# A change to a kernel

A Trainium2 kernel in raw Bass. Each change is traced through the code before it is run; then its result is given, and at the end why.

## The inputs

From the reference program:

~~~python
D_MODEL = 1024
BATCH = 1
SEQ = 1024
DEPTH = 1
DSWA_PATTERNS = ((128, 1), (512, 4), (2048, 16))
DSWA_GROUPS = 3
DSWA_HEADS = 4
DSWA_HEAD_DIM = 64
DSWA_BLOCK = 128
CONV_CH = 256
CONV_WIDTH = 31
GLA_HEADS = 4
GLA_DK = 64
GLA_DV = 128
GLA_GATE_RANK = 16
GLA_TAU = 16.0
GLA_CHUNK = 64
SB_HEADS = 4
SB_HEAD_DIM = 64
SB_BLOCK = 128
N_BRANCH = 4
D_FF = 4 * D_MODEL
NORM_EPS = 1e-6
A_QK = DSWA_GROUPS * DSWA_HEADS * DSWA_HEAD_DIM
A_OUT = DSWA_HEADS * DSWA_HEAD_DIM
C_QK = GLA_HEADS * GLA_DK
C_V = GLA_HEADS * GLA_DV
D_W = SB_HEADS * SB_HEAD_DIM
IN_SPLITS = (A_QK, A_QK, A_QK, 2 * CONV_CH, C_QK, C_QK, C_V, C_V, GLA_GATE_RANK, D_W, D_W, D_W, N_BRANCH * D_MODEL)
IN_WIDTH = sum(IN_SPLITS)
kernel_name = "hybrid_gated_parallel_mixer_block"
_drawn_inputs = setup_inputs
def setup_inputs(seed: int = 0) -> dict:
    key = jax.random.key(seed)
    ks = jax.random.split(key, 26)
    L, D = DEPTH, D_MODEL
    def nrm(k, shape, scale):
        return jax.random.normal(k, shape, jnp.float32) * scale
    def gain(k, shape):
        return 1.0 + nrm(k, shape, 0.05)
    return {
        "x": nrm(ks[0], (BATCH, SEQ, D), 1.0),
        "c": nrm(ks[1], (BATCH, D), 1.0),
        "w_ada": nrm(ks[2], (L, D, 6 * D), 0.5 * D ** -0.5),
        "b_ada": nrm(ks[3], (L, 6 * D), 0.02),
        "g_mix": gain(ks[4], (L, D)),
        "w_in": nrm(ks[5], (L, D, IN_WIDTH), D ** -0.5),
        "q_gain": gain(ks[6], (L, DSWA_HEAD_DIM)),
        "k_gain": gain(ks[7], (L, DSWA_HEAD_DIM)),
        "conv_w": nrm(ks[8], (L, CONV_WIDTH, CONV_CH), CONV_WIDTH ** -0.5),
        "conv_b": nrm(ks[9], (L, CONV_CH), 0.02),
        "conv_ln_g": gain(ks[10], (L, CONV_CH)),
        "conv_ln_b": nrm(ks[11], (L, CONV_CH), 0.02),
        "gla_w_gate": nrm(ks[12], (L, GLA_GATE_RANK, C_QK), GLA_GATE_RANK ** -0.5),
        "gla_b_gate": nrm(ks[13], (L, C_QK), 0.1),
        "gla_o_gain": gain(ks[14], (L, GLA_DV)),
        "w_br_a": nrm(ks[15], (L, A_OUT, D), A_OUT ** -0.5),
        "w_br_b": nrm(ks[16], (L, CONV_CH, D), CONV_CH ** -0.5),
        "w_br_c": nrm(ks[17], (L, C_V, D), C_V ** -0.5),
        "w_br_d": nrm(ks[18], (L, D_W, D), D_W ** -0.5),
        "w_out": nrm(ks[19], (L, D, D), D ** -0.5),
        "g_mlp": gain(ks[20], (L, D)),
        "w_up": nrm(ks[21], (L, D, D_FF), D ** -0.5),
        "w_down": nrm(ks[22], (L, D_FF, D), D_FF ** -0.5),
    }
def setup_inputs(seed=0):
    import zlib
    import numpy as np
    out = dict(_drawn_inputs(seed))
    spreads = {}
    factors = {'q_gain': 8.0,
     'k_gain': 8.0,
     'conv_b': 8.0,
     'conv_ln_g': 5.552,
     'conv_ln_b': 27.231,
     'gla_b_gate': 4.487,
     'gla_o_gain': 5.514}
    for name, (base, spread) in spreads.items():
        noise = np.random.default_rng([zlib.crc32(name.encode()), seed]).standard_normal(out[name].shape)
        drawn = base * np.exp(spread * noise) if base else spread * noise
        out[name] = __import__('jax').numpy.asarray(drawn.astype(out[name].dtype))
    for name, factor in factors.items():
        out[name] = (out[name] * factor).astype(out[name].dtype)
    return out
~~~

## The kernel

This version passes the check below. Parts that the changes do not touch are left out, as marked.

~~~python
from contextlib import ExitStack
import concourse.bass as bass
from concourse import mybir
F32 = mybir.dt.float32
F32R = mybir.dt.float32r
U8 = mybir.dt.uint8
I32 = mybir.dt.int32
ACT = mybir.ActivationFunctionType
ALU = mybir.AluOpType
AX = mybir.AxisListType
P = 128
D = 1024
S = 1024
KT = D // P
HALF = 512
# ... lines 16 to 18 left out
A_TILES = 6
# ... lines 20 to 23 left out
R_AQ, R_AK, R_AV, R_CONV, R_CQ, R_CK, R_CV, R_CR, R_DQ, R_DK, R_DV, R_LOW = 0, 6, 12, 18, 22, 24, 26, 30, 34, 36, 38, 40
PROJ_ROWS = 40 * P + RANK
# ... lines 26 to 28 left out
V_BADA, V_GMIX, V_GMLP, V_CB, V_LNG, V_LNB, V_BG, V_OG, V_QG, V_KG, V_C = 0, 48, 56, 64, 66, 68, 70, 72, 73, 74, 75
# ... lines 30 to 34 left out
def sems(nc, ctx, *names):
    Kernel.in_use += [nc.alloc_semaphore(n) for n in names]
    return Kernel.in_use[-len(names):]
# ... lines 38 to 41 left out
def feature_tiles(ap):
    return ap.rearrange("(t p) c -> p t c", p=P)
# ... lines 44 to 48 left out
class Dense:
    SLOTS = 4
    def __init__(self, nc, k, ctx, w_in):
# ... lines 52 to 60 left out
        self.hi_ready, self.lo_ready, self.done, self.copied = (
            nc.alloc_semaphore(f"dn_{s}") for s in ("hi_ready", "lo_ready", "done", "copied"))
# ... lines 63 to 70 left out
        self.first_gate = len(self.tiles) - len(gates)
# ... lines 72 to 78 left out
    def at(self, own, extra, j):
        s, width = self.slot(j), self.tiles[j][1]
        return own[:, s, :, 0:width] if s < 2 else extra[:, s - 2, :, 0:width]
# ... lines 82 to 87 left out
    def load(self, sp, j):
        column, width, row = self.tiles[j]
# ... lines 90 to 114 left out
    def store(self, sp, j, h):
        column, width, row = self.tiles[j]
# ... lines 117 to 155 left out
    def finish(self, sp, tiles):
        for h in range(NH):
            sp.wait_ge(self.stored[h], 16 * (tiles - self.early))
CONV_CH = 256
CONV_WIDTH = 31
def stage_front(nc, k, dense, x, c, w_ada, b_ada, g_mix, g_mlp, conv_w, conv_b, ln_g, ln_b, b_gate, o_gain, q_gain, k_gain):
# ... lines 162 to 174 left out
    with ExitStack() as ctx:
# ... lines 176 to 182 left out
        def at(name, offset, shape, dt=F32):
            return nc.alloc_sbuf_tensor_at(name, shape, dt, offset=base + offset)
# ... lines 185 to 298 left out
        def _(act):
# ... lines 300 to 351 left out
            for j in range(2 * C, N_TILES):
# ... lines 353 to 359 left out
                if j == VAR_AFTER:
                    act.wait_ge(var_done, 1)
                    nc.scalar.activation(rinv[:, :], ps_stat.rearrange("p h c -> p (h c)"), ACT.Ln, scale=1.0 / CONV_CH,
                                         bias=k.eps[:, 0:1]).then_inc(logged, 1)
# ... lines 364 to 435 left out
        def _(dve):
# ... lines 437 to 442 left out
            def chain(n, first=0, last=KT):
# ... lines 444 to 452 left out
                for kt in range(first, last):
# ... lines 454 to 456 left out
                    if kt == 0:
                        ins = nc.vector.tensor_scalar(total, part, ck, None, ALU.mult)
                    else:
                        dve.wait_ge(ada_step, n * KT + kt)
                        ins = nc.vector.scalar_tensor_tensor(out=total, in0=part, scalar=ck, in1=total, op0=ALU.mult, op1=ALU.add)
# ... lines 462 to 480 left out
            def tap(j):
                for c in range(C):
                    if j == 0:
                        ins = nc.vector.tensor_scalar(acc[:, c, :], padded[:, c, 0:S], k.taps[:, c, 0:1],
                                                      k.cols[:, V_CB + c:V_CB + c + 1], ALU.mult, ALU.add)
                    else:
                        dve.wait_ge(tapped, C * (j - 1) + c + 1)
                        ins = nc.vector.scalar_tensor_tensor(out=acc[:, c, :], in0=padded[:, c, j:j + S], scalar=k.taps[:, c, j:j + 1],
# ... lines 489 to 540 left out
            for c in range(C):
                nc.vector.scalar_tensor_tensor(out=centred[:, c, :], in0=ps_stat.rearrange("p h c -> p (h c)"), scalar=-1.0 / CONV_CH,
                                               in1=acc[:, c, :], op0=ALU.mult, op1=ALU.add).then_inc(centred_ready, 1)
# ... lines 544 to 548 left out
            for c in range(C):
                dve.wait_ge(normed, c + 1)
                nc.vector.tensor_scalar(centred[:, c, :], acc[:, c, :], k.cols[:, V_LNG + c:V_LNG + c + 1],
                                        k.cols[:, V_LNB + c:V_LNB + c + 1], ALU.mult, ALU.add).then_inc(scaled, 1)
# ... lines 553 to 555 left out
def split_product(nc, out, w_hi, w_lo, x_hi, x_lo, first=True, last=True, reopened=False):
# ... lines 557 to 563 left out
BF = 2
NB = D_FF // (BF * P)
TT = S // P
def stage_close(nc, k, dense, w_br, x, w_out, w_up, w_down, out):
# ... lines 568 to 575 left out
    with ExitStack() as ctx:
        def at(name, kb, shape, dt=F32):
            return nc.alloc_sbuf_tensor_at(name, shape, dt, offset=k.h_base + kb * 1024)
# ... lines 579 to 608 left out
        square = at("tl_square", 32, [P, BF, NH, HALF])
# ... lines 610 to 614 left out
        y_in = sems(nc, ctx, *(f"mg_y_in{t}" for t in range(Y_TILES)))
        b_in = sems(nc, ctx, "mg_b_in0", "mg_b_in1")
        g_in = sems(nc, ctx, *(f"mg_in{t}" for t in range(LOGIT_RING)))
        (y_hi_ready, y_lo_ready, b_hi_ready, b_lo_ready, y_done, gate_ready, gated, used) = sems(
            nc, ctx, "mg_y_hi_ready", "mg_y_lo_ready", "mg_b_hi_ready", "mg_b_lo_ready", "mg_y_done", "mg_gate_ready", "mg_gated", "mg_used")
        raw_in = sems(nc, ctx, "tl_raw_in0", "tl_raw_in1")
        rest_in = sems(nc, ctx, *(f"tl_raw_row_in{t}" for t in range(REST, KT)))
        x_in = sems(nc, ctx, *(f"tl_x_in{t}" for t in range(TT)))
        unit_in = sems(nc, ctx, *(f"tl_unit_in{i}" for i in range(len(unit))))
        (diag_ready, gain_done, gain_ready, scaled, hi_ready, lo_ready, mj_hi_ready, mj_lo_ready, out_done, evicted, squared, logged, rooted, normed,
         turned, weighted, shifted, h_hi_ready, h_lo_ready, t_step, t_hi_ready, t_lo_ready, unit_scaled, unit_summed, slot_hi_ready, slot_lo_ready,
         up_done, taken, combined, relu_ready, square_ready, u_hi_ready, u_lo_ready, down_done, summed, out_stored) = sems(
# ... lines 627 to 647 left out
        def row(rows, t):
# ... lines 649 to 705 left out
        def _(sp):
# ... lines 707 to 722 left out
            def load_logits(m):
# ... lines 724 to 729 left out
                for h in range(NH):
                    sp.wait_ge(dense.stored[h], 16 * (dense.first_gate + m - dense.early + 1))
# ... lines 732 to 736 left out
            def load_unit(kind, b, key):
                u = unit_of(kind, b, key)
                if kind == "down":
                    row, column = (b * BF + key[1]) * P, key[0] * HALF
# ... lines 741 to 825 left out
        def _(act):
# ... lines 827 to 837 left out
            def split(t):
# ... lines 839 to 842 left out
                nc.scalar.activation(row(row_hi, t), raw_at(t), ACT.Copy).then_inc(hi_ready, 1)
# ... lines 844 to 866 left out
            def norm(tt):
# ... lines 868 to 872 left out
                nc.scalar.activation(rinv[:, tt:tt + 1], ss[:, tt:tt + 1], ACT.Ln, scale=1.0 / D, bias=k.eps[:, 0:1]).then_inc(logged, 1)
# ... lines 874 to 880 left out
            def relu(b, f, h):
# ... lines 882 to 890 left out
                nc.scalar.activation(square[:, f, h, :], bank(2 * f + h), ACT.Relu).then_inc(relu_ready, 1)
# ... lines 892 to 896 left out
            def high_hidden(b, q):
# ... lines 898 to 901 left out
                nc.scalar.activation(hidden_at(u_hi, b)[:, f, h * HALF:(h + 1) * HALF], square[:, f, h, :], ACT.Copy).then_inc(u_hi_ready, 1)
# ... lines 903 to 996 left out
        def _(pe):
# ... lines 998 to 1017 left out
            def out_tile(tt, c, t0, t1):
                slot = tt % 2
                for t in range(t0, t1):
                    cols = slice(c * HALF, (c + 1) * HALF)
                    last = split_product(nc, pair(slot)[:, c, :], mj_hi[:, slot, t:t + 1, :], mj_lo[:, slot, t:t + 1, :],
                                         row(row_hi, t)[:, cols].unsqueeze(1), row(row_lo, t)[:, cols].unsqueeze(1),
                                         first=(t == 0), last=(t == KT - 1))
# ... lines 1025 to 1033 left out
            def plain(f, kh, h, b):
# ... lines 1035 to 1041 left out
                return split_product(nc, bank(2 * f + h), slot_hi[slot(j)], slot_lo[slot(j)], tokens_of(h_hi, h, kh), tokens_of(h_lo, h, kh),
                                     first=(kh == 0), last=(kh == 1))
# ... lines 1044 to 1133 left out
        def _(dve):
            def merge(m):
# ... lines 1136 to 1142 left out
                else:
# ... lines 1144 to 1146 left out
                    nc.vector.tensor_tensor(merged[:, n], merged[:, n], g, ALU.add).then_inc(used, 1)
# ... lines 1148 to 1150 left out
            def low_row(t):
                dve.wait_ge(hi_ready, t + 1)
                nc.vector.tensor_tensor(row(row_lo, t), raw_at(t), row(row_hi, t).bitcast(F32), ALU.subtract).then_inc(lo_ready, 1)
# ... lines 1154 to 1160 left out
            def sum_units(b, n):
# ... lines 1162 to 1164 left out
                if n == 1:
# ... lines 1166 to 1169 left out
                    nc.vector.tensor_tensor(s1[:, :, :], a21[:, :, :], a22[:, :, :], ALU.add).then_inc(unit_summed, 1)
# ... lines 1171 to 1195 left out
            def evict(tt):
                dve.wait_ge(x_in[tt], 16)
                for c in range(NH):
                    cols = slice(c * HALF, (c + 1) * HALF)
                    dve.wait_ge(out_done, NH * tt + c + 1)
                    nc.vector.tensor_tensor(x1[:, tt, cols], x1[:, tt, cols], pair(tt % 2)[:, c, :], ALU.add).then_inc(evicted, 1)
# ... lines 1202 to 1204 left out
            def modulate(tt):
# ... lines 1206 to 1209 left out
                nc.vector.tensor_tensor(full, full, k.mod[:, M_SH2:M_SH2 + KT].unsqueeze(2).to_broadcast([P, KT, P]), ALU.add).then_inc(shifted, 1)
# ... lines 1211 to 1213 left out
            def difference(n):
# ... lines 1215 to 1228 left out
                elif n == 3:
                    nc.vector.tensor_tensor(t1, t1, t2, ALU.add).then_inc(t_step, 1)
                elif n == 4:
                    nc.vector.tensor_tensor(t2, high(22), t1, ALU.subtract).then_inc(t_step, 1)
                elif n == 5:
                    nc.vector.tensor_tensor(t2, t2, low(22), ALU.add).then_inc(t_step, 1)
# ... lines 1235 to 1240 left out
                else:
                    nc.vector.tensor_tensor(t4, t4, low(21), ALU.add).then_inc(t_step, 1)
# ... lines 1243 to 1245 left out
            def combine(b, n):
                u2 = first_product[:, :]
                if n == 1:
                    dve.wait_ge(up_done, up_count(b, P6))
                    dve.wait_ge(taken, b - PLAIN + 1)
                    nc.vector.tensor_tensor(u2, u2, bank(1), ALU.add).then_inc(combined, 1)
                elif n == 2:
# ... lines 1253 to 1255 left out
                    nc.vector.tensor_tensor(square[:, 1, 1, :], u2, bank(3), ALU.add).then_inc(combined, 1)
                elif n == 3:
                    dve.wait_ge(combined, combined_count(b, 2))
                    nc.vector.tensor_tensor(square[:, 1, 1, :], square[:, 1, 1, :], bank(2), ALU.add).then_inc(combined, 1)
                elif n == 4:
                    dve.wait_ge(up_done, up_count(b, P3))
                    nc.vector.tensor_tensor(square[:, 0, 1, :], u2, bank(2), ALU.add).then_inc(combined, 1)
                else:
                    dve.wait_ge(up_done, up_count(b, P4))
                    nc.vector.tensor_tensor(square[:, 1, 0, :], u2, bank(3), ALU.add).then_inc(combined, 1)
# ... lines 1266 to 1269 left out
            def square_relu(b, f, h):
                n = QUADS.index((f, h)) if b == 0 else 2 * f + h
                dve.wait_ge(relu_ready, 4 * b + n + 1 if b < PLAIN else 4 * PLAIN + b - PLAIN + 1)
                nc.vector.tensor_tensor(square[:, f, h, :], square[:, f, h, :], square[:, f, h, :], ALU.mult).then_inc(square_ready, 1)
# ... lines 1274 to 1303 left out
            def accumulate(b, c, tt):
# ... lines 1305 to 1311 left out
                nc.vector.tensor_tensor(x1[:, tt, cols], x1[:, tt, cols], bank(4 + n % 4), ALU.add).then_inc(summed, 1)
# ... lines 1313 to 1425 left out
UNIT_STEP = (1, 4, 8)
A_HEADS = 4
E = 64
MASKED = -1e30
ROW = A_HEADS * E + 2 * A_HEADS
def query_tokens(ap, g, u):
    if g == 0:
        return ap[..., u * P:(u + 1) * P]
    if g == 1:
        r, b = u // 2, u % 2
        return ap[..., bass.ds(r + 4 * P * b, P, step=4)]
    return ap[..., bass.ds(u, P, step=8)]
def key_tokens(ap, g, u):
    if key_tiles(g, u) == 1:
        return query_tokens(ap, g, u)
# ... lines 1441 to 1443 left out
def head_slot(h):
    return 2 * (h % 2) + h // 2
def key_tiles(g, u):
    return 2 if (g == 0 and u > 0) or (g == 1 and u % 2 == 1) else 1
def stage_window(nc, k, dense):
    UNITS = [(g, u) for g in (2, 1, 0) for u in range(8)]
# ... lines 1450 to 1456 stand in the diff
    ROWS = 6
    TT = S // P
    HE = A_HEADS * E
    slopes = [2.0 ** (-8.0 * (i + 1) / 12) for i in range(12)]
    TILES = [(g, which, j) for g in (2, 1, 0) for which in range(2) for j in range(2)]
    PAIRS_IN = [(g, which) for g in (2, 1, 0) for which in range(2)]
    RANKED = {22: (0, 6), 23: (6, 8)}
    WEIGHED = {23: (0, 6), 24: (6, 8)}
    SUMMED = {23: (0, 2), 24: (2, 4), 25: (4, 6), 26: (6, 8)}
    with ExitStack() as ctx:
# ... lines 1467 to 1479 stand in the diff
        other = at("wa_other", 110, [P, 2 * P])
        prob = at("wa_prob", 84, [P, 3, A_HEADS, 2 * P])
        probT = at("wa_probT", 96, [P, 2, A_HEADS * 2, P])
        rows = at("wa_row", 104, [P, ROWS, ROW])
# ... lines 1484 to 1490 left out
        yT = qk[:, 4:6, :]
        own = qk[:, 6:8, :].rearrange("p t s -> p (t s)").rearrange("p (t c) -> p t c", c=HE)
        first_ps = ctx.enter_context(nc.psum_tensor("wa_ps_first", [P, NH, HALF], F32))
        second_ps = ctx.enter_context(nc.psum_tensor("wa_ps_second", [P, NH, HALF], F32))
        third_ps = ctx.enter_context(nc.psum_tensor("wa_ps_third", [P, 2, HALF], F32))
        ps_n = (first_ps, second_ps)
        ps_s = first_ps[:, :, :].rearrange("p a (b k) -> p (a b) k", k=2 * P)
# ... lines 1498 to 1505 stand in the diff
        scored, biased, max_ready, negmax_ready, exped, p_turned, p_copied, o_done, o_copied = sems(
            nc, ctx, "wa_scored", "wa_biased", "wa_max_ready", "wa_negmax_ready", "wa_exped", "wa_p_turned", "wa_p_copied",
            "wa_o_done", "wa_o_copied")
        stored = sems(nc, ctx, *(f"wa_stored{i}" for i in range(ROWS)))
        part_in, ranked, weighed, step, merged, y_turned, y_copied = sems(
            nc, ctx, "wa_part_in", "wa_ranked", "wa_weighed", "wa_step", "wa_merged", "wa_y_turned", "wa_y_copied")
        block = ctx.enter_context(nc.Block())
# ... lines 1513 to 1519 stand in the diff
            return own_stat[:, UNITS[n][1]] if n >= LAST else rows[:, n % ROWS, HE:ROW]
        def span(n):
            return slice(2 * P - P * key_tiles(*UNITS[n]), 2 * P)
        @block.sync
        def _(sp):
            def load_v(i):
# ... lines 1526 to 1532 stand in the diff
                first = tile_of(g, which, 0)
                sp.dma_start(qk[:, first:first + 2, :], feature_tiles(k.proj[row:row + 2 * P, :])).then_inc(qk_in[m], 16)
            def load_part(i):
                for s in range(ROWS):
                    sp.wait_ge(stored[s], 16 * len([n for n in range(8 * (i + 1)) if n % ROWS == s]))
# ... lines 1538 to 1547 stand in the diff
            dense.move(sp, FROM + PREPARE)
            for n, (g, u) in enumerate(UNITS):
                dense.move(sp, FROM + PREPARE + pieces_before(n) // 3)
                if n == 9:
# ... lines 1552 to 1554 left out
                if n < LAST:
                    sp.wait_ge(o_copied, n + 1)
                    sp.wait_ge(exped, A_HEADS * (n + 1))
                    tokens = k.window[2 - g].rearrange("(m r) c -> r m c", r=UNIT_STEP[g])
                    stream, first = ((0, u * P), (u // 2, (u % 2) * P), (u, 0))[g]
                    sp.dma_start(tokens[stream, first:first + P, :], rows[:, n % ROWS, :]).then_inc(stored[n % ROWS], 16)
            dense.move(sp, FROM + PREPARE + DURING + 1)
            y_rows = feature_tiles(k.mix[Y_A * P:Y_B * P, :])
            for half in range(NH):
                if half == 1:
                    dense.move(sp, FROM + PREPARE + DURING + MERGING - 1)
                sp.wait_ge(y_copied, half + 1)
                sp.dma_start(y_rows[:, :, half * HALF:(half + 1) * HALF], yT[:, :, half * HALF:(half + 1) * HALF]).then_inc(k.window_stored, 16)
            dense.move(sp, FROM + PREPARE + DURING + MERGING - 1)
        @block.scalar
        def _(act):
            def rank_weights(u0, u1):
                act.wait_ge(ranked, 2 if u0 else 1)
                nc.scalar.activation(weight[:, :, u0:u1, :], below[:, :, u0:u1, :], ACT.Exp, scale=E ** -0.5).then_inc(weighed, 1)
            def high_square(t):
# ... lines 1575 to 1577 left out
                nc.scalar.activation(sq_hi[:, t % 2], sq[:, t % 2], ACT.Copy).then_inc(sq_hi_ready, 1)
# ... lines 1579 to 1583 left out
            for t in range(len(TILES)):
# ... lines 1585 to 1587 left out
                nc.scalar.activation(sums, sums, ACT.Ln, scale=1.0 / E, bias=k.eps[:, 0:1]).then_inc(logged, 1)
# ... lines 1589 to 1593 left out
            for n in range(N + 2):
                if n in WEIGHED:
                    rank_weights(*WEIGHED[n])
                if n >= 2:
                    m = n - 2
                    act.wait_ge(p_turned, m + 1)
                    if m >= 2:
                        act.wait_ge(o_done, m - 1)
                    cols = A_HEADS * key_tiles(*UNITS[m])
                    nc.scalar.activation(probT[:, m % 2, 0:cols, :], ps_t[:, 0:cols, :], ACT.Copy).then_inc(p_copied, 1)
                if n < N:
                    act.wait_ge(negmax_ready, n + 1)
                    for h in range(A_HEADS):
                        nc.scalar.activation(prob[:, n % 3, head_slot(h), span(n)], prob[:, n % 3, head_slot(h), span(n)], ACT.Exp,
                                             bias=negmax[:, n % 2, h:h + 1], scale=E ** -0.5,
                                             accum_out=stats(n)[:, A_HEADS + h:A_HEADS + h + 1]).then_inc(exped, 1)
                dense.serve(act, FROM + PREPARE + pieces_before(n) // 3)
            dense.serve(act, FROM + PREPARE + DURING + MERGING - 1)
        @block.tensor
        def _(pe):
            def sums(t):
# ... lines 1615 to 1619 left out
                for h in range(NH):
                    cols = slice(h * HALF, (h + 1) * HALF)
                    nc.tensor.matmul(ps_n[t % 2][:, h, :], head_ones[:, :], sq_hi[:, t % 2, cols], start=True, stop=False)
                    last = nc.tensor.matmul(ps_n[t % 2][:, h, :], head_ones[:, :], sq_lo[:, t % 2, cols], start=False, stop=True)
                last.then_inc(summed, 1)
            def turn_values(n):
                if n % 4 == 0:
                    pe.wait_ge(v_in[n // 4], 16)
                if n >= 2:
                    pe.wait_ge(v_copied, n - 1)
                for a in range(2):
# ... lines 1631 to 1637 stand in the diff
                if n == 0:
                    pe.wait_ge(normed, len(TILES))
                else:
                    pe.wait_ge(biased, n)
                for h in range(A_HEADS):
                    part_rows = slice(E * (h % 2), E * (h % 2) + E)
                    last = nc.tensor.matmul(ps_s[:, head_slot(h), span(n)], query_tokens(qk[part_rows, tile_of(g, 0, h // 2), :], g, u),
                                            key_tokens(qk[part_rows, tile_of(g, 1, h // 2), :], g, u), start=True, stop=True)
                last.then_inc(scored, 1)
            def turn(n):
# ... lines 1648 to 1651 left out
                for h in range(A_HEADS):
                    for j in range(kt):
                        last = nc.tensor.transpose(ps_t[:, h * kt + j, :], prob[:, n % 3, head_slot(h), (2 - kt + j) * P:(3 - kt + j) * P], k.ident[:, :])
                last.then_inc(p_turned, 1)
            def values(n):
# ... lines 1657 to 1662 left out
                for h in range(A_HEADS):
                    for j in range(kt):
                        last = nc.tensor.matmul(ps_o[:, n % 2, h * E:(h + 1) * E], probT[:, n % 2, h * kt + j, :],
                                                v_tok[:, n - kt + 1 + j, h * E:(h + 1) * E], start=(j == 0), stop=(j == kt - 1))
                last.then_inc(o_done, 1)
# ... lines 1668 to 1679 left out
            for t in range(len(TILES)):
                if t in (0, 1, 3):
                    first = 4 * (t - t // 3)
# ... lines 1683 to 1701 left out
        def _(dve):
            count = [0]
            def link(ins):
                count[0] += 1
                ins.then_inc(step, 1)
# ... lines 1707 to 1716 left out
            def merge(u0, u1):
# ... lines 1718 to 1730 left out
                for i in range(3):
                    o = outs[i].rearrange("p t (h e) -> p t h e", e=E)
                    last = nc.vector.tensor_tensor(o, o, weight[:, i, u0:u1].unsqueeze(3).to_broadcast([P, u1 - u0, A_HEADS, E]), ALU.mult)
                link(last)
                link(nc.vector.tensor_tensor(outs[2], outs[2], outs[0], ALU.add))
                nc.vector.tensor_tensor(outs[2], outs[2], outs[1], ALU.add).then_inc(merged, 1)
            def square(t):
                g, which, j = TILES[t]
                dve.wait_ge(qk_in[t // 2], 16)
                if t >= 2:
                    dve.wait_ge(summed, t - 1)
                tile = qk[:, tile_of(g, which, j), :]
                nc.vector.tensor_tensor(sq[:, t % 2], tile, tile, ALU.mult).then_inc(squared, 1)
            def low_square(t):
                dve.wait_ge(sq_hi_ready, t + 1)
                nc.vector.tensor_tensor(sq_lo[:, t % 2], sq[:, t % 2], sq_hi[:, t % 2].bitcast(F32), ALU.subtract).then_inc(sq_lo_ready, 1)
            def copy_values(first):
                for n in range(first, first + 4):
                    dve.wait_ge(turned, n + 1)
                    nc.vector.tensor_copy(v_tok[:, 2 * n:2 * n + 2, :].rearrange("p u e -> p (u e)"), ps_v[:, n % 2, :]).then_inc(v_copied, 1)
            def norm(t):
                g, which, j = TILES[t]
                dve.wait_ge(rooted, t + 1)
                row = V_KG if which else V_QG
# ... lines 1755 to 1786 stand in the diff
            for n in range(N + 3):
                if n < N:
                    g, u = UNITS[n]
                    dve.wait_ge(scored, n + 1)
# ... lines 1791 to 1794 left out
                    nc.vector.tensor_tensor(prob[:, n % 3, :, span(n)], ps_s[:, :, span(n)],
                                            bias[:, 4 * g:4 * g + 4, span(n)], ALU.add).then_inc(biased, 1)
# ... lines 1797 to 1803 left out
                    nc.vector.tensor_scalar(negmax[:, n % 2, :], stats(n)[:, 0:A_HEADS],
                                            -(E ** -0.5), None, ALU.mult).then_inc(negmax_ready, 1)
                if n >= 3:
                    m = n - 3
                    dve.wait_ge(o_done, m + 1)
                    place = own[:, UNITS[m][1], :] if m >= LAST else rows[:, m % ROWS, 0:HE]
                    nc.vector.tensor_copy(place, ps_o[:, m % 2, 0:HE]).then_inc(o_copied, 1)
# ... lines 1811 to 1820 left out
        def _(pool):
            pool.wait_ge(k.linear_stored, 16 * 4)
            nc.gpsimd.iota(rel[:, :], pattern=[[-1, 2 * P]], base=P, channel_multiplier=1,
# ... lines 1824 to 1826 left out
            pool.wait_ge(bias_scaled, 12)
            nc.gpsimd.affine_select(out=bias[:, :, :], in_=bias[:, :, :], compare_op=ALU.is_ge, fill=MASKED, base=P,
                                    pattern=[[0, 12], [-1, 2 * P]], channel_multiplier=1).then_inc(bias_cut, 1)
            pool.wait_ge(bias_cut, 1)
            nc.gpsimd.affine_select(out=bias[:, :, :], in_=bias[:, :, :], compare_op=ALU.is_ge, fill=MASKED, base=0,
                                    pattern=[[0, 12], [1, 2 * P]], channel_multiplier=-1).then_inc(bias_cut, 2)
            dense.lower(pool, FROM + PREPARE + DURING + MERGING)
GLA_HEADS = 4
GLA_TAU = 16.0
CH = P
N_CH = S // CH
LEVELS = 7
def stage_gla(nc, k, w_gate, dense):
    FROM = dense.piece // 3
    PREPARE, LEVEL, STATE, NORM = 8, 7, 2, 5
    HEAD = 6
# ... lines 1843 to 1848 stand in the diff
            return nc.alloc_sbuf_tensor_at(name, shape, dt, offset=base + kb * 1024)
        q = at("gl_q", 0, [P, 2, S])
        kk = at("gl_k", 8, [P, 2, S])
        cum = at("gl_cum", 16, [P, 2, S])
# ... lines 1853 to 1855 left out
        k_tok = at("gl_k_tok", 32, [P, N_CH, 2 * P])
        v_tok = at("gl_v_tok", 40, [P, N_CH, GLA_HEADS * P])
        vT = at("gl_vT", 56, [P, GLA_HEADS, S])
# ... lines 1859 to 1864 left out
        carry = at("gl_carry", 96, [P, 2, N_CH, CH])
        parts = at("gl_parts", 88, [P, 2, 2 * S])
        rT = at("gl_rT", 88, [P, GLA_HEADS, S])
        above = at("gl_above", 88, [P, LEVELS + 2, P])
        pair_xor = at("gl_xor", 93, [P, P], I32)
        s_index = at("gl_s_index", 94, [P, P], I32)
# ... lines 1871 to 1876 stand in the diff
        bank = ctx.enter_context(nc.psum_tensor("gl_bank", [P, 6, HALF], F32))
        low_in, qk_in, v_in, r_in, pre_done, act_step, dve_step, carry_ready, turned, copied = sems(
            nc, ctx, *(f"gl_{s}" for s in ("low_in", "qk_in", "v_in", "r_in", "pre_done", "act_step", "dve_step", "carry_ready", "turned", "copied")))
        index_ready, xor_ready, parted, masks, mask_ready, att_zeroed, dist_ready, decayed, parts_ready, scored, taken = sems(
            nc, ctx, *(f"gl_{s}" for s in ("index_ready", "xor_ready", "parted", "masks", "mask_ready", "att_zeroed", "dist_ready", "decayed",
                                           "parts_ready", "scored", "taken")))
        update_done, state_ready, o_done, o_copied, squared, summed, gate_step, used = sems(
            nc, ctx, *(f"gl_{s}" for s in ("update_done", "state_ready", "o_done", "o_copied", "squared", "summed", "gate_step", "used")))
# ... lines 1885 to 1900 left out
        def _(sp):
            sp.wait_ge(k.stick_stored, 16)
            dense.finish(sp, dense.first_gate - R_CONV)
            sp.dma_start(low[:, :], k.proj[R_LOW * P:R_LOW * P + RANK, :]).then_inc(low_in, 16)
            sp.dma_start(wg[:, :], w_gate[0]).then_inc(low_in, 16)
            sp.dma_start(vT[:, :, :], feature_tiles(k.proj[R_CV * P:(R_CV + 4) * P, :])).then_inc(v_in, 16)
            sp.dma_start(q[:, :, :], feature_tiles(k.proj[R_CQ * P:(R_CQ + 2) * P, :])).then_inc(qk_in, 16)
            sp.dma_start(kk[:, :, :], feature_tiles(k.proj[R_CK * P:(R_CK + 2) * P, :])).then_inc(qk_in, 16)
# ... lines 1909 to 1915 stand in the diff
                sp.dma_start(k.mix[(Y_C + h) * P:(Y_C + h + 1) * P, :], oT[:, h, :]).then_inc(k.linear_stored, 16)
            dense.move(sp, FROM + PREPARE + LEVEL + STATE + NORM - 1)
        @block.gpsimd
        def _(pool):
# ... lines 1920 to 1938 left out
            dense.lower(pool, FROM + PREPARE)
            for j in range(2, LEVELS + 1):
                distances(j)
                dense.lower(pool, FROM + PREPARE + j - 1)
            dense.lower(pool, FROM + PREPARE + LEVEL + STATE + NORM)
        @block.tensor
        def _(pe):
# ... lines 1946 to 1951 left out
            def turn_keys(n):
                pe.wait_ge(copied, N_CH + n - 1)
# ... lines 1954 to 1956 left out
            def level(j, m):
                n = j * PAIRS + m
                if n == 2:
                    pe.wait_ge(copied, N_CH + N_CH // 2)
# ... lines 1961 to 1984 left out
            def outputs(n):
# ... lines 1986 to 1999 left out
                last.then_inc(o_done, 1)
# ... lines 2001 to 2014 left out
            pe.wait_ge(v_in, 16)
# ... lines 2016 to 2040 left out
        def _(act):
            count = [0]
            def link(ins):
                count[0] += 1
                ins.then_inc(act_step, 1)
# ... lines 2046 to 2049 left out
            def square(h):
                nc.scalar.activation(sq[:, h % 2], oT[:, h, :], ACT.Square).then_inc(squared, 1)
            dense.serve(act, FROM + 1)
            act.wait_ge(pre_done, 1)
            for c in range(2):
                last = nc.scalar.activation(pre[:, c, :], pre_bank(c).rearrange("p h c -> p (h c)"), ACT.Identity,
                                            bias=k.cols[:, V_BG + c:V_BG + c + 1])
# ... lines 2057 to 2072 left out
            for n in range(N_CH):
                act.wait_ge(o_done, n + 1)
# ... lines 2075 to 2077 left out
            act.wait_ge(o_copied, N_CH)
# ... lines 2079 to 2082 left out
            def gate_link(ins):
                steps[0] += 1
                ins.then_inc(gate_step, 1)
# ... lines 2086 to 2101 left out
        def _(dve):
            def step(ins, n):
                ins.then_inc(dve_step, 1)
                dve.wait_ge(dve_step, n)
            def level_parts(j):
                dve.wait_ge(decayed, j)
                if j == 2:
                    dve.wait_ge(turned, N_CH + N_CH // 2)
# ... lines 2110 to 2151 left out
            dve.wait_ge(qk_in, 32)
# ... lines 2153 to 2157 left out
            for n in range(N_CH // 2):
                dve.wait_ge(turned, N_CH + n + 1)
# ... lines 2160 to 2167 left out
            for n in range(N_CH - 1):
                dve.wait_ge(update_done, n + 1)
                if n >= 1:
                    dve.wait_ge(o_done, n)
                for c in range(2):
                    new = state[:, (n + 1) % 2, c, :]
                    part = turn_bank(n)[:, c * P:(c + 1) * P]
                    if n == 0:
                        ins = nc.vector.tensor_copy(new, part)
                    else:
                        dve.wait_ge(state_ready, 2 * n)
                        ins = nc.vector.scalar_tensor_tensor(out=new, in0=state[:, n % 2, c, :], scalar=last_decay[:, c, n:n + 1],
                                                             in1=part, op0=ALU.mult, op1=ALU.add)
                    ins.then_inc(state_ready, 1)
# ... lines 2182 to 2189 left out
def stage_stick(nc, k, dense):
    FROM = dense.piece // 3
    HEAD, EACH = 6, 2
    LAG = 4
    with ExitStack() as ctx:
# ... lines 2195 to 2197 left out
        qk = ctx.enter_context(nc.sbuf_tensor("sb_qk", [P, 4, S], F32))
# ... lines 2199 to 2201 left out
        vT = ctx.enter_context(nc.sbuf_tensor("sb_vT", [P, 2, S], F32))
# ... lines 2203 to 2212 left out
        v_loaded, q_loaded, turned, v_copied, below_set, below_cut, matrices_ready = sems(
            nc, ctx, "sb_v_loaded", "sb_q_loaded", "sb_turned", "sb_v_copied", "sb_below_set", "sb_below_cut", "sb_matrices_ready")
        (z_done, mag_ready, exped, logged, plus_ready, cut, hi_ready, lo_ready, passed, cum_done, arg_ready, w_ready, w_cut, o_done, o_copied,
         z_read) = sems(
# ... lines 2217 to 2240 left out
        def _(sp):
            sp.wait_ge(k.conv_stored, 16)
            dense.finish(sp, dense.early + 6)
            sp.dma_start(vT[:, :, :], feature_tiles(k.proj[R_DV * P:(R_DV + 2) * P, :])).then_inc(v_loaded, 16)
            sp.dma_start(qk[:, :, :], feature_tiles(k.proj[R_DQ * P:(R_DQ + 4) * P, :])).then_inc(q_loaded, 16)
# ... lines 2246 to 2248 left out
            sp.dma_start(feature_tiles(k.mix[Y_D * P:Y_TILES * P, :]), yT[:, :, :]).then_inc(k.stick_stored, 16)
        @block.tensor
        def _(pe):
# ... lines 2252 to 2286 left out
            def values(n):
# ... lines 2288 to 2297 left out
                last.then_inc(o_done, 1)
# ... lines 2299 to 2318 left out
        def _(dve):
            def take_scores(n):
# ... lines 2321 to 2325 left out
                nc.vector.tensor_scalar(zs[:, n % 4, :, c], ps_z[:, :, c], E ** -0.5, None, ALU.mult).then_inc(z_read, 1)
            def softplus(n):
# ... lines 2328 to 2333 left out
                nc.vector.scalar_tensor_tensor(out=plus[:, n % 2, :, c], in0=zs[:, n % 4, :, c], scalar=0.0, in1=mag[:, n % 2, :, c],
                                               op0=ALU.max, op1=ALU.add).then_inc(plus_ready, 1)
# ... lines 2336 to 2339 left out
            def argument(n):
                c = cols(n)
                dve.wait_ge(cum_done, n + 1)
                if n >= 3:
                    dve.wait_ge(o_done, n - 2)
                nc.vector.tensor_tensor(w[:, n % 3, :, c], zs[:, n % 4, :, c], ps_c[:, :, c], ALU.subtract).then_inc(arg_ready, 1)
            def take(s):
                dve.wait_ge(o_done, [n for n in range(N) if segment(n) == s][-1] + 1)
# ... lines 2348 to 2367 left out
        def _(act):
            def logs(n):
# ... lines 2370 to 2377 left out
                nc.scalar.activation(mag[:, n % 2, :, c], mag[:, n % 2, :, c], ACT.Ln, bias=1.0).then_inc(logged, 1)
# ... lines 2379 to 2428 left out
def build(nc, a, out):
    k = Kernel()
    Kernel.in_use = []
    k.proj = nc.dram_tensor("proj", (PROJ_ROWS, S), F32, kind="Internal").ap()
# ... lines 2433 to 2435 left out
    with ExitStack() as ctx:
        def sb(name, shape, dt=F32):
            return ctx.enter_context(nc.sbuf_tensor(name, shape, dt))
        k.ident = sb("ident", [P, P])
# ... lines 2440 to 2448 left out
        k.ss = sb("tl_ss", [P, S // P])
        k.rinv = sb("tl_rinv", [P, S // P])
        with ExitStack() as front:
            k.h_hi = front.enter_context(nc.sbuf_tensor("h_hi", [P, KT, S], F32R))
# ... lines 2453 to 2458 stand in the diff
                        a["conv_ln_g"], a["conv_ln_b"], a["gla_b_gate"], a["gla_o_gain"], a["q_gain"], a["k_gain"])
            recycle_semaphores(nc)
            stage_stick(nc, k, dense)
            stage_gla(nc, k, a["gla_w_gate"], dense)
# ... lines 2463 to 2481 left out
~~~

## The check

Each version is built for the chip and then run in the instruction-level simulator with its race detector on. The run must end, and the outputs must be finite and agree with the reference within bounds. A version can fail by a data race, a semaphore race, a deadlock, NaN or inf, wrong values, a read of memory that it has not written, or a refusal by the build. The simulator fills memory that was never written with NaN and refuses most reads of bytes that still belong to an earlier tile.

## Change 1, to the kernel above

~~~diff
--- before.py
+++ after.py
@@ -1450,7 +1450,7 @@
     N = len(UNITS)
     LAST = 2 * 8
     FROM = dense.piece // 3
-    HEAD, PREPARE, DURING, MERGING = 6, 8, 6, 4
+    HEAD, PREPARE, DURING, MERGING = 3, 8, 6, 4
     UNIT_PIECES = 3 * DURING
     def pieces_before(n):
         return min(UNIT_PIECES, 3 * (n // 4) + min(n % 4, 3))
@@ -1467,13 +1467,13 @@
         base = -(-nc.sbuf_base // 64) * 64
         def at(name, kb, shape, dt=F32):
             return nc.alloc_sbuf_tensor_at(name, shape, dt, offset=base + int(kb * 1024))
-        qk = at("wa_qk", 0, [P, 12, S])
+        qk = k.window_qk
         v_tok = at("wa_v_tok", 48, [P, N, HE])
         bias = at("wa_bias", 72, [P, 12, 2 * P])
-        vT = at("wa_vT", 84, [P, 2, 2, S])
+        vT = [k.window_vT, at("wa_vT1", 84, [P, 2, S])]
         sq = at("wa_sq", 100, [P, 2, S])
         sq_lo = at("wa_sq_lo", 100, [P, 2, S], F32R)
-        sq_hi = at("wa_sq_hi", 112, [P, 2, S], F32R)
+        sq_hi = at("wa_sq_hi", 92, [P, 2, S], F32R)
         head_ones = at("wa_head_ones", 120, [P, P], F32R)
         rel = at("wa_rel", 108, [P, 2 * P])
         odd = at("wa_odd", 109, [P, 2 * P], I32)
@@ -1498,8 +1498,7 @@
         ps_t = second_ps[:, :, :].rearrange("p a (b k) -> p (a b) k", k=P)
         ps_v = ps_o = third_ps
         odd_step, = sems(nc, ctx, "wa_odd_step")
-        qk_in = sems(nc, ctx, *(f"wa_qk_in{m}" for m in range(A_TILES)))
-        v_in = sems(nc, ctx, *(f"wa_v_in{g}" for g in range(3)))
+        qk_in, v_in = k.qk_in, k.v_in
         squared, sq_hi_ready, sq_lo_ready, ones_ready, summed, logged, rooted, normed, turned, v_copied, rel_ready, bias_scaled, bias_cut = sems(
             nc, ctx, "wa_squared", "wa_sq_hi_ready", "wa_sq_lo_ready", "wa_ones_ready", "wa_summed", "wa_logged", "wa_rooted", "wa_normed",
             "wa_turned", "wa_v_copied", "wa_rel_ready", "wa_bias_scaled", "wa_bias_cut")
@@ -1513,7 +1512,7 @@
         def tile_of(g, which, j):
             return 4 * g + 2 * which + j
         def pieces_at(t):
-            return 1 + (t % 2 if t >= 3 else 0) + (t == len(TILES) - 1)
+            return 2 if 1 <= t <= 9 else 1
         def halves_by(t):
             return (HEAD + sum(pieces_at(i) for i in range(t))) // 3
         def stats(n):
@@ -1526,7 +1525,7 @@
                 row = (R_AV + 2 * (2 - i)) * P
                 if i >= 2:
                     sp.wait_ge(turned, 4 * (i - 1))
-                sp.dma_start(vT[:, i % 2], feature_tiles(k.proj[row:row + 2 * P, :])).then_inc(v_in[i], 16)
+                sp.dma_start(vT[i % 2][:, :, :], feature_tiles(k.proj[row:row + 2 * P, :])).then_inc(v_in[i], 16)
             def load_qk(m):
                 g, which = PAIRS_IN[m]
                 row = ((R_AK if which else R_AQ) + 2 * g) * P
@@ -1538,10 +1537,8 @@
                 sp.dma_start(part[:, i], k.window[i].rearrange("(t p) c -> p t c", p=P)).then_inc(part_in, 16)
             sp.wait_ge(k.linear_stored, 16 * 4)
             dense.finish(sp, dense.first_gate)
-            load_v(0)
-            load_qk(0)
             load_v(1)
-            for m in range(1, A_TILES):
+            for m in range(4, A_TILES):
                 load_qk(m)
             dense.move(sp, FROM)
             load_v(2)
@@ -1631,7 +1628,7 @@
                     g, u = UNITS[2 * n + a]
                     for c in range(2):
                         last = nc.tensor.transpose(ps_v[:, n % 2, (2 * a + c) * P:(2 * a + c + 1) * P],
-                                                   query_tokens(vT[:, n // 4 % 2, c, :], g, u), k.ident[:, :])
+                                                   query_tokens(vT[n // 4 % 2][:, c, :], g, u), k.ident[:, :])
                 last.then_inc(turned, 1)
             def scores(n):
                 g, u = UNITS[n]
@@ -1755,32 +1752,35 @@
                 tile = qk[:, tile_of(g, which, j), :]
                 nc.vector.scalar_tensor_tensor(out=tile, in0=tile, scalar=k.cols[:, row:row + 1], in1=ps_n[t % 2][:, :, :].rearrange("p h c -> p (h c)"),
                                                op0=ALU.mult, op1=ALU.mult).then_inc(normed, 1)
+            def biases(first):
+                for i in range(first, first + 4):
+                    place = 4 * (i // 4) + head_slot(i % 4)
+                    slope = -slopes[i] * UNIT_STEP[i // 4] * E ** 0.5
+                    if i < 8:
+                        ins = nc.vector.tensor_scalar(bias[:, place, :], rel[:, :], slope, None, ALU.mult)
+                    else:
+                        ins = nc.vector.scalar_tensor_tensor(out=bias[:, place, :], in0=rel[:, :], scalar=slope, in1=other[:, :],
+                                                             op0=ALU.mult, op1=ALU.add)
+                    ins.then_inc(bias_scaled, 1)
+            square(0)
+            square(1)
+            low_square(0)
+            copy_values(0)
+            low_square(1)
+            copy_values(4)
             dve.wait_ge(rel_ready, 2)
             nc.vector.tensor_scalar(odd[:, :], odd[:, :], 1, None, ALU.bitwise_and).then_inc(odd_step, 1)
             dve.wait_ge(odd_step, 1)
             nc.vector.tensor_scalar(other[:, :], odd[:, :], MASKED, None, ALU.mult).then_inc(odd_step, 1)
             dve.wait_ge(odd_step, 2)
-            for i in range(12):
-                place = 4 * (i // 4) + head_slot(i % 4)
-                slope = -slopes[i] * UNIT_STEP[i // 4] * E ** 0.5
-                if i < 8:
-                    ins = nc.vector.tensor_scalar(bias[:, place, :], rel[:, :], slope, None, ALU.mult)
-                else:
-                    ins = nc.vector.scalar_tensor_tensor(out=bias[:, place, :], in0=rel[:, :], scalar=slope, in1=other[:, :],
-                                                         op0=ALU.mult, op1=ALU.add)
-                ins.then_inc(bias_scaled, 1)
-            square(0)
-            square(1)
-            copy_values(0)
-            low_square(0)
-            copy_values(4)
-            low_square(1)
             for t in range(len(TILES)):
                 if t + 2 < len(TILES):
                     square(t + 2)
                 norm(t)
                 if t == 1:
                     copy_values(8)
+                if 2 <= t < 5:
+                    biases(4 * (t - 2))
                 if t + 2 < len(TILES):
                     low_square(t + 2)
             dve.wait_ge(bias_cut, 3)
@@ -1843,6 +1843,7 @@
     PAIRS = N_CH // 2
     GROUPS = (LEVELS + 1) * PAIRS
     with ExitStack() as ctx:
+        window_base = -(-nc.sbuf_base // 64) * 64
         last_decay = ctx.enter_context(nc.sbuf_tensor("gl_last", [P, 2, N_CH], F32))
         base = -(-nc.sbuf_base // 64) * 64
         def at(name, kb, shape, dt=F32):
@@ -1871,6 +1872,8 @@
         distance = at("gl_parting", 95, [P, P])
         mask = at("gl_mask", 104, [P, LEVELS + 1, P], I32)
         state = at("gl_state", 108, [P, 2, 2, P])
+        k.window_qk = nc.alloc_sbuf_tensor_at("wa_qk", [P, 2 * A_TILES, S], F32, offset=window_base)
+        k.window_vT = nc.alloc_sbuf_tensor_at("wa_vT0", [P, 2, S], F32, offset=window_base + 112 * 1024)
         sq = att[:, 0:2].rearrange("p m r x -> p m (r x)")
         rinv = att[:, 2:4].rearrange("p m r x -> p m (r x)")
         sig = q
@@ -1909,7 +1912,13 @@
             dense.move(sp, FROM + PREPARE + LEVEL)
             sp.wait_ge(scored, GROUPS)
             sp.dma_start(rT[:, :, :], feature_tiles(k.proj[R_CR * P:(R_CR + 4) * P, :])).then_inc(r_in, 16)
+            dense.finish(sp, dense.first_gate)
+            sp.dma_start(k.window_vT[:, :, :], feature_tiles(k.proj[(R_AV + 4) * P:(R_AV + 6) * P, :])).then_inc(k.v_in[0], 16)
             dense.move(sp, FROM + PREPARE + LEVEL + STATE)
+            sp.wait_ge(o_done, N_CH)
+            for m, row in enumerate((R_AQ + 4, R_AK + 4, R_AQ + 2, R_AK + 2)):
+                first = (8, 10, 4, 6)[m]
+                sp.dma_start(k.window_qk[:, first:first + 2, :], feature_tiles(k.proj[row * P:(row + 2) * P, :])).then_inc(k.qk_in[m], 16)
             for h in range(GLA_HEADS):
                 dense.move(sp, FROM + PREPARE + LEVEL + STATE + h)
                 sp.wait_ge(used, 3 * h + 3)
@@ -2453,6 +2462,8 @@
             k.h_lo = front.enter_context(nc.sbuf_tensor("h_lo", [P, KT, S], F32R))
             k.conv_stored, k.stick_stored, k.linear_stored, k.window_stored = (
                 nc.alloc_semaphore(n) for n in ("conv_stored", "stick_stored", "linear_stored", "window_stored"))
+            k.qk_in = [nc.alloc_semaphore(f"wa_qk_in{m}") for m in range(A_TILES)]
+            k.v_in = [nc.alloc_semaphore(f"wa_v_in{g}") for g in range(3)]
             k.h_base = nc.sbuf_base - 2 * KT * S * 4
             dense = Dense(nc, k, front, a["w_in"])
             stage_front(nc, k, dense, a["x"], a["c"], a["w_ada"], a["b_ada"], a["g_mix"], a["g_mlp"], a["conv_w"], a["conv_b"],
~~~

### Trace

1. The hunks in order.
- Window constants: `HEAD` goes from 6 to 3.
- Window buffers: `qk` and the first `vT` come from `k`. The second `vT` sits at 84 KiB and `sq_hi` moves from 112 to 92.
- `qk_in` and `v_in` come from `k`.
- `pieces_at` is 2 for t in 1..9, else 1.
- The sync queue drops `load_v(0)` and `load_qk(0..3)`.
- `turn_values` indexes the `vT` list.
- Vector: `biases(first)` runs at t = 2, 3, 4, and the squares and value copies move ahead of `rel_ready`.
- `stage_gla`: `window_base`, two tensors at window offsets, and five early DMAs behind `dense.finish` and `o_done`.
- `build`: nine semaphores.

2. Constants. The old pieces sum to 12 + 5 + 1 = 18, and 6 + 18 = 24. The new ones sum to 9*2 + 3 = 21, and 3 + 21 = 24. Both equal 3 * `PREPARE`, so `halves_by(12)` is 8 as before.

3. Window bytes, in KiB: `qk` 0-48, `v_tok` 48-72, `bias` 72-84, `vT[1]` 84-92, `sq_hi` 92-100, `sq`/`sq_lo` 100-108, `rel`/`odd`/`other` 108-111, `vT[0]` 112-120, `head_ones` from 120. The live preparation buffers are disjoint. `prob` (84-96) covers `vT[1]` and half of `sq_hi`, and `probT` (96-104) covers the rest. The first `prob` write follows `scored`, whose matmul follows `pe.wait_ge(normed, len(TILES))`. By then every `sums(t)` has read `sq_hi`, and `copy_values` has waited for all twelve `turned`. Closed.

4. Do the two bases agree? `window_base` is taken before `gl_last` is entered, and that tensor is released with the stage's ExitStack. The window computes the same rounding of `nc.sbuf_base` later. The lines between the two stage calls are left out. No printed line allocates there.

5. Early rows against tiles. `PAIRS_IN` starts (2,0), (2,1), (1,0), (1,1), so tiles are 8, 10, 4, 6. The DMAs use `first` = 8, 10, 4, 6 with rows `R_AQ + 4`, `R_AK + 4`, `R_AQ + 2`, `R_AK + 2`, on `qk_in[0..3]`. The value load takes `R_AV + 4`, which is `load_v(0)`'s row, on `v_in[0]`. The remaining loop `range(4, A_TILES)` covers group 0. Each semaphore gets one 16, except none twice. Matched.

6. Can `dense.finish(sp, dense.first_gate)` hang inside the GLA stage? It waits for the stores of the tiles before `first_gate`, which this same queue issues in earlier stages, while only FROM + 15 has been moved. From there to the end of the window remain 22 - 15 + 18 = 25 units. The gates are 4096/128 = 32 tiles, all after `first_gate`. All 18 window tiles precede them. No hang.

7. Does the new `sp.wait_ge(o_done, N_CH)` starve the PE of weights? The move before it is FROM + 17, and the next one, h = 0, is also FROM + 17. Nothing is delayed until the h = 1 move.

8. What do the early DMAs overwrite? `gl_last` is 2*8*4 = 64 bytes, so GLA offsets lie about 64 bytes above window ones. Tiles 4-11 (16-48 KiB) cover the last 64 bytes of `kk`, then `cum`, an unprinted region near 24, `k_tok`, and the first part of GLA `v_tok`. Scores, state updates and outputs use these, and the eighth `o_done` follows them. After it come the norm buffers: `sq` and `rinv` in `att`, `sig = q` at 0-8, `rT` at 88-104. `q` is not touched, because tiles 0-3 load only after `linear_stored`. The place of `oT` is left out. `vT` at 56-72 has exactly its shape, while `att`, `q` and `rT` are occupied. The printed lines show no clash. For 112-120, the highest printed GLA buffer is `state`, ending at 110 KiB.

9. Vector work now runs before `rel_ready`, which used to carry the pool queue's `linear_stored` wait. Can it hit a store of `oT` still in flight? `square(0)` and `square(1)` write 100-108. `copy_values(0)` writes `v_tok[:, 0:8]`, 48-56 KiB, the rest of GLA `v_tok`, dead after `o_done`; a GLA `vT` would begin 64 bytes past its end. `copy_values(4)` writes 56-64 and waits for `turned` 5, hence `v_in[1]`, which `load_v(1)` raises after `sp.wait_ge(k.linear_stored, 16 * 4)`. Closed.

10. `rT` against `sq` and `sq_hi`: the Vector queue has already passed its GLA gating when it reaches `square(0)`. `sq_hi` follows `squared`. PSUM: `turn_values(0)` may find `v_in[0]` met early and would write `third_ps` while, if there were no barrier between blocks, GLA reads could remain. The Trainium skill does not say what a Block's end does, so this is the residual risk. `recycle_semaphores` between stages also presumes that engines meet there, and no printed line shows an unordered pair.

11. Order on the PE. The old order put `copy_values(0)` before `low_square(0)`, which requires the turns of t = 0 ahead of `sums(0)`. The new order does `low_square(0)` first; it needs only `sq_hi_ready` from ScalarE, whose input `squared` is already up. Then `copy_values(0)` meets turns 0-3. Turn 2 waits `v_copied` 1, raised by the first copy. `low_square(1)` then `copy_values(4)`: `sums(1)` finds its operands, and turn 6 waits `v_copied` 5. At t = 1, `copy_values(8)` needs turns that follow `sums(2)`, fed by `low_square(2)` at t = 0. No cycle.

12. `vT[0]` reuse: `load_v(2)` waits `turned` 4, so turns 0-3 have read 112-120. Turn 8 waits `v_in[2]`. Closed.

13. Biases: t = 2, 3, 4 give 0-3, 4-7, 8-11, so twelve increments meet `pool.wait_ge(bias_scaled, 12)`. `other` is finished behind `odd_step` 2 before the loop, and `bias_cut` 3 is awaited after it. The pool queue's iotas wait on nothing from Vector in the printed lines.

14. The semaphores on `k` come from `nc.alloc_semaphore` and are not in `Kernel.in_use`, so the recycle after the front does not touch them. Nine more stay live; the page gives 256 per core and the printed lists are well below that.

15. No fault was found. The riskiest access is the write of `window_qk` tiles 4-11 over live-looking GLA buffers, closed by `sp.wait_ge(o_done, N_CH)`. The remaining doubt is the unprinted GLA buffers and the block boundary in step 10. The forecast is a pass.

Verdict before the run: it passes the check (chance of passing: 72 in 100).

### Result

The version passed the check. It also gave the right result on a Trainium2 chip.

## Why change 1 passed

A near version read memory that it had not written, or went out of bounds:

~~~text
RuntimeError: Attempt to read data for sbuf tensor wa_qk_7444 (id: 83) accessed memory that's potentially conflicting with
  - gl_next_qk_5762 (line 1849, 
~~~

From that version to this one:

~~~diff
--- before.py
+++ after.py
@@ -1468,8 +1468,8 @@
         def at(name, kb, shape, dt=F32):
             return nc.alloc_sbuf_tensor_at(name, shape, dt, offset=base + int(kb * 1024))
-        qk = at("wa_qk", 0, [P, 12, S])
+        qk = k.window_qk
         v_tok = at("wa_v_tok", 48, [P, N, HE])
         bias = at("wa_bias", 72, [P, 12, 2 * P])
-        vT = [at("wa_vT0", 112, [P, 2, S]), at("wa_vT1", 84, [P, 2, S])]
+        vT = [k.window_vT, at("wa_vT1", 84, [P, 2, S])]
         sq = at("wa_sq", 100, [P, 2, S])
         sq_lo = at("wa_sq_lo", 100, [P, 2, S], F32R)
@@ -1844,4 +1844,5 @@
     GROUPS = (LEVELS + 1) * PAIRS
     with ExitStack() as ctx:
+        window_base = -(-nc.sbuf_base // 64) * 64
         last_decay = ctx.enter_context(nc.sbuf_tensor("gl_last", [P, 2, N_CH], F32))
         base = -(-nc.sbuf_base // 64) * 64
@@ -1872,6 +1873,6 @@
         mask = at("gl_mask", 104, [P, LEVELS + 1, P], I32)
         state = at("gl_state", 108, [P, 2, 2, P])
-        next_qk = at("gl_next_qk", 16, [P, 8, S])
-        next_vT = at("gl_next_vT", 112, [P, 2, S])
+        k.window_qk = nc.alloc_sbuf_tensor_at("wa_qk", [P, 2 * A_TILES, S], F32, offset=window_base)
+        k.window_vT = nc.alloc_sbuf_tensor_at("wa_vT0", [P, 2, S], F32, offset=window_base + 112 * 1024)
         sq = att[:, 0:2].rearrange("p m r x -> p m (r x)")
         rinv = att[:, 2:4].rearrange("p m r x -> p m (r x)")
@@ -1913,10 +1914,10 @@
             sp.dma_start(rT[:, :, :], feature_tiles(k.proj[R_CR * P:(R_CR + 4) * P, :])).then_inc(r_in, 16)
             dense.finish(sp, dense.first_gate)
-            sp.dma_start(next_vT[:, :, :], feature_tiles(k.proj[(R_AV + 4) * P:(R_AV + 6) * P, :])).then_inc(k.v_in[0], 16)
+            sp.dma_start(k.window_vT[:, :, :], feature_tiles(k.proj[(R_AV + 4) * P:(R_AV + 6) * P, :])).then_inc(k.v_in[0], 16)
             dense.move(sp, FROM + PREPARE + LEVEL + STATE)
             sp.wait_ge(o_done, N_CH)
             for m, row in enumerate((R_AQ + 4, R_AK + 4, R_AQ + 2, R_AK + 2)):
-                first = (4, 6, 0, 2)[m]
-                sp.dma_start(next_qk[:, first:first + 2, :], feature_tiles(k.proj[row * P:(row + 2) * P, :])).then_inc(k.qk_in[m], 16)
+                first = (8, 10, 4, 6)[m]
+                sp.dma_start(k.window_qk[:, first:first + 2, :], feature_tiles(k.proj[row * P:(row + 2) * P, :])).then_inc(k.qk_in[m], 16)
             for h in range(GLA_HEADS):
                 dense.move(sp, FROM + PREPARE + LEVEL + STATE + h)
~~~

The change could most easily have broken where DMAs in the GLA stage fill bytes that the next stage reads. Two things must agree: the address and the tensor under which the bytes were written. `window_base` is taken before `gl_last` is entered, so it matches the base that the window stage computes. The tensors made there are handed on through `qk = k.window_qk` and `vT = [k.window_vT, ...]`, so writer and reader use one tensor.

The near version wrote `gl_next_qk` at the GLA `base` plus 16 KiB and read a second tensor, `wa_qk`. Its message says that the read of `wa_qk` conflicts with `gl_next_qk`: bytes that still belong to another tile. That is the rule which decides the case; it comes from the check and the message.

The code shows a second error there. `gl_last` takes 2 * 8 * 4 = 64 bytes, so the data would land 64 bytes, or 16 fp32 values, too high. `gl_next_vT` and `wa_vT0` are also two tensors, with the same shift of 64 bytes. Wrong values on a chip from that shift are likely, not run.

The tile indices were right in both versions: (4, 6, 0, 2) from tile 4 on equals (8, 10, 4, 6).

The trace in hindsight. The forecast was right. Step 4 checked that the two bases agree and step 8 counted the 64 bytes of `gl_last`, which are half of what the near version got wrong. The other half, that the reading stage must use the very tensor that was written, is closed by no step, although `qk = k.window_qk` does it; step 15 ranked the `o_done` order highest instead. Steps 4, 6, 8 and 10 rest partly on what is not shown: allocations between the stages, where the stores before `first_gate` are issued, where `oT` lies, and what the end of a Block does. The pass settles those doubts for the simulator, and the right result on a Trainium2 chip was seen too.

To carry over. When a DMA for a later stage is issued in an earlier one, check that writer and reader use the same tensor object, and that its offset is taken from the later stage's base, before any allocation local to the earlier stage moves it.
